# A change to a kernel

A Trainium2 kernel in Tile. Each change is traced through the code before it is run; then its result is given, and at the end why.

## The inputs

From the reference program:

~~~python
D_MODEL = 2048
BATCH = 1
SEQ = 1024
DEPTH = 1
GRID_W = 64
CTX_LEN = 256
D_INNER = D_MODEL
W_A = D_INNER // 2
W_B = D_INNER - W_A
HG_HEADS = 8
HG_DK = W_A // HG_HEADS
HG_DV = W_A // HG_HEADS
ML_HEADS = 4
ML_DH = W_B // ML_HEADS
CHUNK = 64
CONV_K = 3
N_IN = 5 * W_A + 5 * W_B + 4 * ML_HEADS
ALPHA = (2 * DEPTH) ** 0.25
BETA = (8 * DEPTH) ** -0.25
LN_EPS = 1e-5
NORM_EPS = 1e-6
kernel_name = "hymba_hgrn2_mlstm_bidir_dit_block"
_first_inputs = setup_inputs
_narrow_inputs = setup_inputs
~~~

The reference program's inputs, by name, type and shape:

~~~text
x: float32 [1, 1024, 2048]
c: float32 [1, 2048]
ctx: float32 [1, 256, 2048]
c_ctx: float32 [2048]
w_mod: float32 [1, 2048, 6144]
b_mod: float32 [1, 6144]
w_in: float32 [1, 2048, 10256]
conv_w: float32 [1, 3, 3, 2048]
conv_b: float32 [1, 2048]
hg_lb: float32 [2, 2, 1024]
ml_gate_b: float32 [1, 4, 4]
hg_norm_w: float32 [1, 1024]
ml_norm_w: float32 [1, 1024]
w_out: float32 [1, 2048, 2048]
ln_g: float32 [1, 2048]
ln_b: float32 [1, 2048]
~~~

## The kernel

This version passes the check below. Parts that the changes do not touch are left out, as marked.

~~~python
from contextlib import nullcontext
import numpy as np
import concourse.bacc as bacc
import concourse.bass as bass
import concourse.tile as tile
from concourse import mybir
from concourse.bass_utils import run_bass_kernel_spmd
F32 = mybir.dt.float32
F32R = mybir.dt.float32r
U8 = mybir.dt.uint8
AF = mybir.ActivationFunctionType
ALU = mybir.AluOpType
PSUM = bass.MemoryType.PSUM
DRAM = bass.MemoryType.DRAM
D = 2048
NT = 1024
NC = 256
KT = 16
P = 128
# ... lines 20 to 23 left out
CMQ, CMK, CMV, CMO, CMZ, CG = 5120, 6144, 7168, 8192, 9216, 10240
ALPHA = 2.0 ** 0.25
LN_EPS = 1e-5
NORM_EPS = 1e-6
GW = 64
PW = GW + 2
def view(t, off, dims):
    return bass.AP(t.tensor, t.offset + off, [list(t.ap[0])] + [list(d) for d in dims])
class Body:
    def __init__(self, tc, nc, a):
        self.tc, self.nc, self.a = tc, nc, a
# ... lines 35 to 45 stand in the diff
        item = [gen, 0]
        self.sides.append(item)
        return item
    def advance(self, item):
        try:
            item[1] = next(item[0]) or 1
        except StopIteration:
            self.sides.remove(item)
    def tick(self):
        for item in list(self.sides):
            if item not in self.sides:
                continue
            item[1] -= 1
            if item[1] <= 0:
                self.advance(item)
    def finish(self, *items):
        for item in items:
            while item is not None and item in self.sides:
                self.advance(item)
    def run(self):
        tc = self.tc
        with tc.tile_pool(name="const", bufs=1) as self.cp, \
                tc.tile_pool(name="hts", bufs=1) as self.hp, \
# ... lines 69 to 75 stand in the diff
                        self.prelude()
                    with tc.tile_pool(name="ph1", bufs=1) as self.mp:
                        self.phase_ctx()
                with tc.tile_pool(name="ph2", bufs=1) as self.mp:
                    self.phase_mlstm()
                with tc.tile_pool(name="ph3", bufs=1) as self.mp:
                    self.phase_hgrn()
            with tc.tile_pool(name="ph4", bufs=1) as self.mp, \
                    tc.tile_pool(name="pso", bufs=8, space=PSUM) as self.psp:
                self.phase_out()
# ... lines 86 to 92 stand in the diff
        self.nhalf = cp.tile([P, 8], F32, name="nhalf")
        nc.vector.memset(self.nhalf, -0.5)
        self.colv = cp.tile([P, P], F32, name="colv")
        self.cwt = cp.tile([P, 16, 9], F32, name="cwt")
        self.lb = cp.tile([P, 16], F32, name="lb")
        self.oml = cp.tile([P, 16], F32, name="oml")
        self.modc = cp.tile([P, 2, 16, 2], F32, name="modc")
        self.ccol = cp.tile([P, 16], F32, name="ccol")
        self.cols = cp.tile([P, 3, 8, 8], F32, name="gcols")
        self.gbias = cp.tile([64, 2], F32, name="gbias")
# ... lines 103 to 108 left out
        self.m0 = cp.tile([64, 1], F32, name="m0")
        self.ctx_ws = cp.tile([P, 2, 8], F32, name="ctx_ws")
# ... lines 111 to 117 left out
    def vectors(self):
        nc, a, mp = self.nc, self.a, self.mp
# ... lines 120 to 130 left out
        p0 = self.mx()
# ... lines 132 to 137 left out
        p1 = self.mx()
        nc.tensor.transpose(p1[:, 0:P], r1, self.ident)
        nc.vector.tensor_copy(view(self.cwt, 0, [[9, 16]]), self.colv[:, 112:128])
        nc.vector.tensor_copy(view(self.cwt, 1, [[1, 8], [9, 16]]),
                              p1[:, 0:P].rearrange("p (b r) -> p b r", r=16))
        l0 = view(self.colv, 80, [[16, 2], [1, 8]])
        l1 = view(self.colv, 88, [[16, 2], [1, 8]])
        m = mp.tile([P, 2, 8], F32, name="lb_m")
        e0 = mp.tile([P, 2, 8], F32, name="lb_e0")
        e1 = mp.tile([P, 2, 8], F32, name="lb_e1")
        nc.vector.tensor_tensor(out=m, in0=l0, in1=l1, op=ALU.max)
        nc.vector.tensor_tensor(out=e0, in0=l0, in1=m, op=ALU.subtract)
        nc.vector.tensor_tensor(out=e1, in0=l1, in1=m, op=ALU.subtract)
        nc.scalar.activation(out=e0, in_=e0, func=AF.Exp)
        nc.scalar.activation(out=e1, in_=e1, func=AF.Exp)
        nc.vector.tensor_tensor(out=m, in0=e0, in1=e1, op=ALU.add)
        nc.vector.reciprocal(out=m, in_=m)
# ... lines 155 to 161 stand in the diff
            parts = []
            n2 = nk // 2
            if deep:
                free = [f"hh0{i}" for i in range(8)] + [f"hl0{i}" for i in range(8)]
                n = self.wslot
                self.wslot += 1
                raw = self.hp.tile([P, nk, wd], F32, tag=free[n % 4], name=self.nm("wraw"))
                hi = self.hp.tile([P, nk, wd], F32R, tag=free[4 + n % 6], name=self.nm("whi"))
                lo = self.hp.tile([P, nk, wd], F32R, tag=free[10 + n % 6], name=self.nm("wlo"))
                (c0, w), = cols
                nc.sync.dma_start(out=raw, in_=src[k0 * P:(k0 + nk) * P, c0:c0 + w]
                                  .rearrange("(k p) n -> p k n", p=P))
# ... lines 174 to 180 stand in the diff
                                  .rearrange("(k p) n -> p k n", p=P))
                off += w
            for s in range(2):
                hi = self.wp.tile([P, n2, wd], F32R, tag="whi", bufs=3, name=self.nm("whi"))
                lo = self.wp.tile([P, n2, wd], F32R, tag="wlo", bufs=3, name=self.nm("wlo"))
                r = raw[:, s * n2:(s + 1) * n2, :]
                nc.scalar.copy(hi, r)
                nc.vector.tensor_tensor(out=lo, in0=r, in1=hi.bitcast(F32), op=ALU.subtract)
                parts += [(hi[:, i, :], lo[:, i, :]) for i in range(n2)]
        return parts
    def mm3(self, o, hi, lo, xh, xl, start, stop, wst):
        mm = self.nc.tensor.matmul
        if wst:
            mm(o, hi, xh, start=start, stop=False, skip_group_check=True)
            mm(o, hi, xl, start=False, stop=False, skip_group_check=True)
            mm(o, lo, xh, start=False, stop=stop, skip_group_check=True)
        else:
            mm(o, xh, hi, start=start, stop=False, skip_group_check=True)
            mm(o, xh, lo, start=False, stop=False, skip_group_check=True)
            mm(o, xl, hi, start=False, stop=stop, skip_group_check=True)
    def unit_a(self, c0, done, halves=(0, 1)):
        ps = {b: self.pj([P, 512]) for b in halves}
        for kg in range(2):
            parts = self.weights(self.a["w_in"], [(c0, P)], kg * 8, 8)
            for b in halves:
                for kk in range(8):
                    k = kg * 8 + kk
                    self.mm3(ps[b], *parts[kk], *self.xht(k, b), k == 0, k == KT - 1, True)
                    if kk == 3:
                        self.tick()
                if kg == 1:
                    done(b, ps[b])
                self.tick()
    def unit_b(self, cols, done):
        ps = [self.pj([P, 2, 256]) for _ in range(4)]
        for kg in range(4):
            parts = self.weights(self.a["w_in"], cols, kg * 4, 4)
            for b in range(4):
                for kk in range(4):
                    k = kg * 4 + kk
                    xh, xl = self.xht(k, b // 2)
                    for j in range(2):
                        t0 = (b % 2) * 256 + j * P
                        self.mm3(ps[b][:, j, :], *parts[kk], xh[:, t0:t0 + P], xl[:, t0:t0 + P],
                                 k == 0 and j == 0, k == KT - 1, False)
                if kg == 3:
                    done(b, ps[b])
                self.tick()
    def ctx_step(self, ps, kind, c0, kg):
        parts = self.weights(self.a["w_in"], [(c0, 256)], kg * 4, 4)
        for kk in range(4):
            self.ctx_mm(ps, kind, *parts[kk], kg * 4 + kk)
    def ctx_mm(self, ps, kind, hi, lo, k):
        xh, xl = self.cht(k)
        for j in range(2):
            s = slice(j * P, (j + 1) * P)
            first, last = k == 0 and j == 0, k == KT - 1
            if kind == "a":
                self.mm3(ps[:, j, :], hi[:, s], lo[:, s], xh, xl, first, last, True)
            else:
                self.mm3(ps[:, j, :], hi, lo, xh[:, s], xl[:, s], first, last, False)
    def ctx_unit(self, kind, c0, done):
        ps = self.pj([P, 2, 256])
        for kg in range(4):
            self.ctx_step(ps, kind, c0, kg)
            if kg == 3:
                done(ps)
            self.tick()
    def cht(self, k):
        return self.cth[k // 2][:, k % 2, :], self.ctl[k // 2][:, k % 2, :]
    def xht(self, k, b):
        return self.hth[b][k // 2][:, k % 2, :], self.htl[b][k // 2][:, k % 2, :]
    def alloc_ht(self, b):
        self.hth[b] = [self.hp.tile([P, 2, 512], F32R, tag=f"hh{b}{k}", name=self.nm("hh")) for k in range(8)]
        self.htl[b] = [self.hp.tile([P, 2, 512], F32R, tag=f"hl{b}{k}", name=self.nm("hl")) for k in range(8)]
    def prelude(self):
        nc, a, mp = self.nc, self.a, self.mp
        cr = mp.tile([32, P], F32, name="c_rows")
        cs = mp.tile([32, P], F32, name="c_sig")
        with self.tc.high_priority():
            nc.scalar.dma_start(out=cr[0:16], in_=a["c"].rearrange("o (r p) -> (o r) p", p=P))
            nc.scalar.dma_start(out=cr[16:32], in_=a["c_ctx"].rearrange("(r p) -> r p", p=P))
            nc.scalar.dma_start(out=self.ident, in_=a["k_ident"])
            nc.scalar.activation(out=cs, in_=cr, func=AF.Sigmoid)
# ... lines 265 to 285 stand in the diff
        self.alloc_ht(1)
        self.cth = [t[:, :, 256:512] for t in self.hth[1]]
        self.ctl = [t[:, :, 256:512] for t in self.htl[1]]
        xa = []
        for i in range(2):
            xt = [self.hp.tile([P, 1024], F32, tag=f"hh0{i * 2 + s}", name=self.nm("cx")) for s in range(2)]
            for s in range(2):
                nc.scalar.dma_start(out=xt[s], in_=a["ctx"][i * P:(i + 1) * P, s * 1024:(s + 1) * 1024])
            self.ln_norm(xt)
            xa.append(xt)
# ... lines 296 to 340 stand in the diff
        pc = self.mx()
        for j in range(4):
            nc.tensor.matmul(pc[:, j * 2:j * 2 + 2], rows[:, j * P:(j + 1) * P], self.comb,
                             start=True, stop=True)
        dst = self.modc[:, :, 2 * e:2 * e + 2, :]
        nc.vector.tensor_tensor(out=dst, in0=pc[:, 0:8].rearrange("p (c j s) -> p c j s", j=2, s=2),
                                in1=view(self.colv1, 2 * e, [[16, 2], [1, 2], [0, 2]]), op=ALU.add)
    def gate_gen(self):
        nc, a, mp = self.nc, self.a, self.mp
        for u in range(8):
            acc = mp.tile([P, 256], F32, tag="m_bc", bufs=3, name=self.nm("gate_acc"))
            c0 = 2 * D + u * 256
            for kg in range(4):
                with self.tc.high_priority():
                    raw = self.wp.tile([P, 4, 256], F32, tag="wraw", bufs=2, name=self.nm("wraw"))
                    nc.sync.dma_start(out=raw, in_=a["w_mod"][kg * 512:(kg + 1) * 512, c0:c0 + 256]
                                      .rearrange("(k p) n -> p k n", p=P))
                    for kk in range(4):
                        col = self.ccol[:, kg * 4 + kk:kg * 4 + kk + 1]
                        if kg == 0 and kk == 0:
                            nc.vector.tensor_scalar(out=acc, in0=raw[:, kk, :], scalar1=col, scalar2=None,
                                                    op0=ALU.mult)
                        else:
                            nc.vector.scalar_tensor_tensor(out=acc, in0=raw[:, kk, :], scalar=col, in1=acc,
                                                           op0=ALU.mult, op1=ALU.add)
                yield 8
            row = mp.tile([1, 256], F32, tag="m_bc", bufs=3, name=self.nm("gate_row"))
            nc.gpsimd.dma_start(out=row, in_=a["b_mod"][:, c0:c0 + 256])
            pg = self.mx()
# ... lines 370 to 372 left out
    def ln_norm(self, xt):
        nc, mp = self.nc, self.mp
# ... lines 375 to 383 left out
        for t in xt:
            nc.vector.tensor_scalar(out=t, in0=t, scalar1=mv[:, 0:1], scalar2=rs, op0=ALU.subtract, op1=ALU.mult)
    def ln_kp(self, xa, kp, which, hi, lo):
        nc, mp = self.nc, self.mp
        pt = self.mx()
        per = 16 // len(xa[0])
        for kk in range(2):
# ... lines 391 to 394 left out
        raw = mp.tile([P, 2, 256], F32, tag="h_raw", bufs=2, name=self.nm("h_raw"))
        for kk in range(2):
            k = kp * 2 + kk
            sc, sh = self.modc[:, 1, k, which:which + 1], self.modc[:, 0, k, which:which + 1]
            src = pt[:, kk * 256:(kk + 1) * 256]
            if kk == 0:
                nc.vector.tensor_scalar(out=raw[:, kk, :], in0=src, scalar1=sc, scalar2=sh,
                                        op0=ALU.mult, op1=ALU.add)
            else:
                nc.scalar.activation(out=raw[:, kk, :], in_=src, func=AF.Identity, scale=sc, bias=sh)
        nc.scalar.copy(hi, raw)
        (nc.vector if which or kp % 2 else nc.gpsimd).tensor_tensor(out=lo, in0=raw, in1=hi.bitcast(F32), op=ALU.subtract)
    def lat_load(self, i, xa):
        nc, mp = self.nc, self.mp
        for j in range(2):
            xt = mp.tile([P, D], F32, tag="xt", bufs=2, name=self.nm("xt"))
# ... lines 411 to 413 left out
            xa.append([xt])
            yield
    def lat_gen(self, i, xa):
        b, o = i // 2, (i % 2) * 256
        for kp in range(8):
            self.ln_kp(xa, kp, 0, self.hth[b][kp][:, :, o:o + 256], self.htl[b][kp][:, :, o:o + 256])
            yield
    def gates_gen(self, banks, T, ctx):
        nc, mp = self.nc, self.mp
# ... lines 423 to 434 left out
        for bi, ps in enumerate(banks):
            gs = mp.tile([32, 512], F32, tag="g_sb" if ctx else "m_t1", bufs=1 if ctx else 2, name=self.nm("g_sb"))
            nc.scalar.copy(gs[:, :step], ps[0:32, :step])
            for i, dst in ((0, li), (1, lf)):
                pg = self.mx()
# ... lines 440 to 442 left out
                rev = view(dst[32:64], T - 1 - bi * step, [[-1, step]])
                nc.scalar.activation(out=rev, in_=pg[32:64, :step], func=AF.Identity,
                                     bias=self.gbias[32:64, i:i + 1])
            yield
# ... lines 447 to 449 left out
        V.scalar_tensor_tensor(out=t1, in0=t2, scalar=1.0, in1=t1, op0=ALU.subtract, op1=ALU.subtract)
        nc.scalar.activation(out=t2, in_=t2, func=AF.Ln)
        yield
        V.tensor_tensor(out=t2, in0=t2, in1=t1, op=ALU.subtract)
        V.scalar_tensor_tensor(out=lf, in0=lf, scalar=0.0, in1=t2, op0=ALU.min, op1=ALU.subtract)
        nc.gpsimd.memset(t1, 1.0)
        if nch > 1:
            nc.gpsimd.memset(view(t1, 0, [[CH, nch]]), 0.0)
        V.tensor_tensor_scan(out=b, data0=t1, data1=lf, initial=0.0, op0=ALU.mult, op1=ALU.add)
        yield
        V.tensor_tensor_scan(out=m, data0=lf, data1=li, initial=0.0 if ctx else self.m0,
                             op0=ALU.add, op1=ALU.max)
        V.tensor_tensor(out=li, in0=li, in1=b, op=ALU.subtract)
        V.tensor_tensor(out=b, in0=b, in1=m, op=ALU.subtract)
        yield
# ... lines 465 to 471 left out
        V.tensor_tensor(out=w, in0=a3, in1=view(nml, 0, [[1, nch], [0, CH]]), op=ALU.add)
        V.tensor_scalar(out=t1, in0=t1, scalar1=0.0, scalar2=None, op0=ALU.min)
        def natural(dst, src, func, scale=1.0):
            nc.scalar.activation(out=dst[0:32], in_=src[0:32], func=func, scale=scale)
            nc.scalar.activation(out=view(dst[32:64], T - 1, [[-1, T]]), in_=src[32:64], func=func, scale=scale)
        natural(t2, t1, AF.Exp)
        if ctx:
            V.tensor_copy(self.m0, m[:, T - 1:T])
            yield
            pg = self.mx()
            for j in range(2):
                nc.tensor.transpose(pg[:, j * 64:(j + 1) * 64], t2[:, j * P:(j + 1) * P], self.ident[0:64, 0:64])
            V.tensor_copy(view(self.ctx_ws, 0, [[8, 2], [4, 2], [1, 4]]),
                          view(pg, 0, [[64, 2], [32, 2], [1, 4]]))
            return
        yield
# ... lines 488 to 501 left out
        yield
        V.tensor_tensor(out=n3, in0=n3, in1=view(mpv, 0, [[1, nch], [0, CH]]), op=ALU.add)
# ... lines 504 to 506 left out
        for qi, src in enumerate((an, t2, en)):
            yield
            pg = self.mx()
            for c in range(nch):
                nc.tensor.transpose(pg[:, c * 64:(c + 1) * 64], src[:, c * P:(c + 1) * P],
                                    self.ident[0:64, 0:64])
            V.tensor_copy(view(self.cols, qi * 64, [[8, nch], [4, 2], [1, 4]]),
                          view(pg, 0, [[64, nch], [32, 2], [1, 4]]))
    def gates_mm(self, b):
        ps = self.pj([P, 512])
        for k in range(KT):
            xh, xl = self.xht(k, b)
            self.nc.tensor.matmul(ps[0:32, :], self.wg[:, k, :], xh, start=(k == 0), stop=False)
            self.nc.tensor.matmul(ps[0:32, :], self.wg[:, k, :], xl, start=False, stop=(k == KT - 1))
            if k % 6 == 5:
# ... lines 522 to 551 stand in the diff
            if h == 2:
                self.finish(*lat)
                lat = [self.side(self.chain([], self.lat_load(1, xa[1]), self.lat_gen(1, xa[1]),
                                            self.lat_load(2, xa[2]), self.lat_gen(2, xa[2]),
                                            self.lat_load(3, xa[3])))]
            self.ctx_unit("a", CFF + h * P, lambda ps, h=h: fs.append(self.side(self.ctx_f(h, 0, ps))))
            self.ctx_unit("a", CFB + h * P, lambda ps, h=h: fs.append(self.side(self.ctx_f(h, 1, ps))))
            def i_done(ps, h=h):
                self.finish(*fs)
                fs.clear()
                fs.append(self.side(self.ctx_i(h, ps)))
            self.ctx_unit("b", CI + h * P, i_done)
        self.finish(*lat)
        lat = self.side(self.lat_gen(3, xa[3]))
        gb0 = self.gates_mm(0)
        self.finish(*fs)
        self.early = {}
        for c0 in (CMQ, CMQ + P, CMK):
# ... lines 570 to 575 stand in the diff
        kk = mp.tile([P, 2, NC], F32, tag="c_k", name=self.nm("c_k"))
        for j in range(2):
            ch = 8 + h * 2 + j
            pad = mp.tile([P, NC + 2], F32, tag="c_pad", bufs=2, name=self.nm("c_pad"))
            V.memset(pad[:, 0:1], 0.0)
            V.memset(pad[:, NC + 1:NC + 2], 0.0)
            nc.scalar.copy(pad[:, 1:NC + 1], ps[:, j, :])
            acc = mp.tile([P, NC], F32, tag="c_acc", name=self.nm("c_acc"))
            V.tensor_scalar(out=acc, in0=pad[:, 0:NC], scalar1=self.cwt[:, ch, 3:4],
                            scalar2=self.colv[:, 48 + ch:49 + ch], op0=ALU.mult, op1=ALU.add)
            for tap in (1, 2):
                V.scalar_tensor_tensor(out=acc, in0=pad[:, tap:tap + NC], scalar=self.cwt[:, ch, 3 + tap:4 + tap],
                                       in1=acc, op0=ALU.mult, op1=ALU.add)
            sg = mp.tile([P, NC], F32, tag="c_sg", name=self.nm("c_sg"))
            nc.scalar.activation(out=sg, in_=acc, func=AF.Sigmoid)
            V.scalar_tensor_tensor(out=kk[:, j, :], in0=acc, scalar=1.0 / 16.0, in1=sg,
                                   op0=ALU.mult, op1=ALU.mult)
            yield
        yield
        kt = mp.tile([P, 2, 256], F32, tag="c_kt", bufs=2, name=self.nm("c_kt"))
        self.c_kt = getattr(self, "c_kt", {})
        self.c_kt[h] = kt
        pt = self.mx()
        for c in range(2):
            for j in range(2):
                nc.tensor.transpose(pt[:, (c * 2 + j) * P:(c * 2 + j + 1) * P],
                                    kk[:, j, c * P:(c + 1) * P], self.ident)
        nc.scalar.copy(kt, pt.rearrange("p (c n) -> p c n", n=256))
    def ctx_v(self, h, psv):
        nc, mp = self.nc, self.mp
        kt = self.c_kt[h]
        for d in range(2):
            vw = mp.tile([P, 2, 257], F32, tag="c_vw", bufs=2, name=self.nm("c_vw"))
            for c in range(2):
                col = self.ctx_ws[:, c, d * 4 + h:d * 4 + h + 1]
                nc.vector.tensor_scalar(out=vw[:, c, 0:256], in0=psv[:, c, :], scalar1=col,
                                        scalar2=None, op0=ALU.mult)
                nc.vector.tensor_copy(vw[:, c, 256:257], col)
            yield
            for j in range(2):
                pu = self.mx()
                for c in range(2):
                    nc.tensor.matmul(pu[:, 0:257], kt[:, c, j * P:(j + 1) * P], vw[:, c, :],
                                     start=(c == 0), stop=(c == 1))
                st = mp.tile([P, 257], F32, tag="c_st", bufs=2, name=self.nm("c_st"))
                nc.scalar.copy(st, pu[:, 0:257])
                nc.gpsimd.dma_start(out=self.d_ms[h, d, j], in_=st)
                yield
    def ctx_f(self, h, d, ps):
        nc, mp = self.nc, self.mp
        V = nc.vector
        for j in range(2):
            hc = d * 8 + h + j
            f = mp.tile([P, NC], F32, tag="c_f", bufs=2, name=self.nm("c_f"))
# ... lines 630 to 632 left out
            pr = mp.tile([P, NC + 1], F32, tag="c_pr", name=self.nm("c_pr"))
            one = 0 if d == 1 else NC
            V.memset(pr[:, one:one + 1], 1.0)
            if d == 1:
                V.tensor_tensor_scan(out=pr[:, 1:NC + 1], data0=f, data1=f, initial=1.0,
                                     op0=ALU.mult, op1=ALU.min)
                ex = pr[:, 0:NC]
            else:
                rf = view(f, NC - 1, [[-1, NC]])
                V.tensor_tensor_scan(out=view(pr, NC - 1, [[-1, NC]]), data0=rf, data1=rf,
                                     initial=1.0, op0=ALU.mult, op1=ALU.min)
                ex = pr[:, 1:NC + 1]
            kd = mp.tile([P, NC], F32, tag="c_kd", bufs=2, name=self.nm("c_kd"))
            V.tensor_scalar(out=kd, in0=f, scalar1=-1.0, scalar2=1.0, op0=ALU.mult, op1=ALU.add)
            V.tensor_tensor(out=kd, in0=kd, in1=ex, op=ALU.mult)
            yield
            pt = self.mx()
# ... lines 650 to 652 left out
            nc.scalar.copy(kt, pt[:, 0:256].rearrange("p (c n) -> p c n", n=P))
            self.kds[h + j, d] = kt
    def ctx_i(self, h, psv):
        nc, mp = self.nc, self.mp
        v = mp.tile([P, 2, 256], F32, tag="c_v", name=self.nm("c_v"))
        nc.scalar.copy(v, psv)
        yield
        for j in range(2):
            pu = self.mx()
# ... lines 662 to 666 left out
            nc.scalar.copy(st, pu[:, 0:256].rearrange("p (d n) -> p d n", n=P))
            nc.gpsimd.dma_start(out=self.d_hs[h + j].rearrange("d p n -> p d n"), in_=st)
            yield
    def phase_mlstm(self):
        nc, mp = self.nc, self.mp
# ... lines 672 to 674 left out
        for h in range(MH):
            self.mlstm_head(h)
            if h == 0:
                self.gside = self.side(self.gate_gen())
        self.finish(self.tail)
        self.finish(self.gside)
    def mlstm_head(self, h):
        nc, mp = self.nc, self.mp
# ... lines 683 to 688 left out
        def qk(which, j):
            pads = {}
            def done(b, ps):
                if not pads:
                    self.finish(*convs)
                    if which == 0 and j == 0:
                        self.finish(self.tail)
# ... lines 696 to 699 left out
                    nc.gpsimd.memset(view(pad, PW, [[PW, 16], [PW - 1, 2]]), 0.0)
                pad = pads[0]
                nc.scalar.copy(pad[:, 1 + b * 8:9 + b * 8, 1:65], ps.rearrange("p (r w) -> p r w", w=GW))
                pads[b + 1] = True
                if len(pads) == 3:
                    convs[:] = [self.side(self.conv_gen(which, h * 2 + j, j, pad, alloc(which)))]
            return done
        c0 = (CMQ + h * 256, CMK + h * 256)
        if h == 0:
            gg = self.side(self.gates_gen(self.gbanks, NT, False))
        for which in range(2):
# ... lines 711 to 720 left out
            if h == 0 and which == 0:
                self.finish(gg)
        self.finish(*convs[:0])
        sg = self.side(self.chain(convs, self.scores_gen(st)))
        v1 = mp.tile([P, 8, 257], F32, tag="m_v", name=self.nm("m_v"))
        nc.gpsimd.memset(v1[:, :, 256:257], 1.0)
        self.unit_b([(CMV + h * 256, 256)],
                    lambda b, ps: nc.scalar.copy(v1[:, b * 2:b * 2 + 2, 0:256], ps))
        self.finish(sg)
        hs = mp.tile([P, 8, 256], F32, tag="m_kh", name=self.nm("m_h"))
        sw = self.side(self.sweep_gen(h, st, v1, hs))
# ... lines 732 to 749 left out
        self.finish(sw)
        self.tail = self.side(self.my_gen(h, hs))
    def chain(self, items, *gens):
        for it in list(items):
            while it in self.sides:
                yield
        yield
        for gen in gens:
            yield from gen
    def conv_gen(self, which, ch, j, pad, dst):
        nc, mp = self.nc, self.mp
        V = nc.vector
        ch = which * 8 + ch
        for hb in range(2):
            acc = mp.tile([P, 8, GW], F32, tag="m_t1", bufs=2, name=self.nm("m_acc"))
            for tap in range(9):
                dy, dx = tap // 3, tap % 3
                src = pad[:, hb * 8 + dy:hb * 8 + dy + 8, dx:dx + GW]
                wc = self.cwt[:, ch, tap:tap + 1]
                if tap == 0:
                    V.tensor_scalar(out=acc, in0=src, scalar1=wc, scalar2=self.colv[:, 48 + ch:49 + ch],
                                    op0=ALU.mult, op1=ALU.add)
                else:
                    V.scalar_tensor_tensor(out=acc, in0=src, scalar=wc, in1=acc, op0=ALU.mult, op1=ALU.add)
                if tap in (2, 5):
                    yield
# ... lines 776 to 780 left out
            yield
    def scores_gen(self, st):
        nc, mp = self.nc, self.mp
# ... lines 784 to 787 left out
        for g in range(2):
            pt = self.mx()
            for c in range(4):
                cc = (g * 4 + c) * P
                for j in range(2):
                    nc.tensor.matmul(pt[:, c * P:(c + 1) * P], k[:, j, cc:cc + P], q[:, j, cc:cc + P],
                                     start=(j == 0), stop=(j == 1))
            nc.scalar.copy(sc[:, g * 4:g * 4 + 4, :], pt.rearrange("p (c t) -> p c t", t=P))
            yield
        for c2 in range(4):
            pt = self.mx()
            for c in range(2):
                for j in range(2):
                    cc = (c2 * 2 + c) * P
                    nc.tensor.transpose(pt[:, (c * 2 + j) * P:(c * 2 + j + 1) * P], k[:, j, cc:cc + P],
                                        self.ident)
            nc.scalar.copy(kt[:, c2 * 2:c2 * 2 + 2, :], pt.rearrange("p (c n) -> p c n", n=256))
            yield
    def sweep_gen(self, h, st, v1, hs):
        nc, mp = self.nc, self.mp
# ... lines 808 to 810 left out
        for d in range(2):
            t = mp.tile([P, 2, 257], F32, tag=f"m_cn{d}", name=self.nm("m_cn"))
            nc.gpsimd.dma_start(out=t, in_=self.d_ms[h, d].rearrange("j p n -> p j n"))
            cn.append(t)
            t = mp.tile([P, 8], F32, tag=f"m_dec{d}", name=self.nm("m_dec"))
            nc.gpsimd.dma_start(out=t, in_=self.d_dec[d * 32 + h:d * 32 + h + 1, :].to_broadcast([P, 8]))
            dec.append(t)
        def prep(step, d):
# ... lines 819 to 825 left out
            V.scalar_tensor_tensor(out=w, in0=bc[:, 0, :], scalar=self.cols[:, 0, c, ci:ci + 1],
# ... lines 827 to 883 left out
    def put_y(self, pt, scale, gate, yt, r0, g, tag, n):
        nc, mp = self.nc, self.mp
        nc.vector.scalar_tensor_tensor(out=yt, in0=pt, scalar=scale, in1=gate, op0=ALU.mult, op1=ALU.mult)
        hl = []
        for i in range(2):
            hl.append(mp.tile([P, 512], F32R, tag=tag, bufs=n, name=self.nm("yhl")))
# ... lines 890 to 894 left out
        nc, mp = self.nc, self.mp
# ... lines 896 to 906 left out
        nc, mp = self.nc, self.mp
# ... lines 908 to 915 left out
    def hgrn_head(self, h):
        nc, mp = self.nc, self.mp
        V = nc.vector
        T = NT
# ... lines 920 to 924 left out
                st["kk"] = mp.tile([P, 2, T], F32, tag="h_kk", name=self.nm("h_kk"))
# ... lines 926 to 937 left out
                V.tensor_scalar(out=st["kk"][:, d, s], in0=fv, scalar1=-1.0, scalar2=1.0,
                                op0=ALU.mult, op1=ALU.add)
# ... lines 940 to 952 left out
        def z_done(b, ps):
            if not zt:
                self.finish(*turns)
                zt.append(mp.tile([P, T], F32, tag="h_z", name=self.nm("h_z")))
# ... lines 957 to 961 left out
        self.tail = self.side(self.hout_gen(h, st, v, zt[0]))
    def v_gen(self, v, vt, b):
        yield
        pt = self.mx()
        for c in range(4):
            cc = b * 4 + c
            self.nc.tensor.transpose(pt[:, c * P:(c + 1) * P], vt[:, cc * P:(cc + 1) * P], self.ident)
        self.nc.scalar.copy(v[:, b * 4:b * 4 + 4, :], pt.rearrange("p (c t) -> p c t", t=P))
    def levels_gen(self, st):
        nc, mp = self.nc, self.mp
        V = nc.vector
        T = NT
        qq, kk, ff = st["qq"], st["kk"], st["ff"]
        sc = mp.tile([P, T], F32, tag="h_sc", name=self.nm("h_sc"))
        st["sc"] = sc
        def kmix(lv, g):
            B = 1 << lv
            km = mp.tile([P, 512], F32, tag="h_t2", bufs=3, name=self.nm("h_km"))
            nc.scalar.copy(view(km, 0, [[2 * B, 512 // (2 * B)], [B, 2], [1, B]]),
                           view(kk, g * 512, [[2 * B, 512 // (2 * B)], [T + B, 2], [1, B]]))
# ... lines 982 to 985 left out
        def tiles(kms, rhs, n):
            pt = self.mx()
            p3 = pt[:, 0:8 * n].rearrange("p (c t) -> p c t", t=n)
            for c in range(8):
                cc = (c % 4) * P
                for j in range(NQ):
                    q0 = j * TW
                    nc.tensor.matmul(p3[q0:q0 + TW, c, :], kms[c // 4][:, cc + q0:cc + q0 + TW], rhs(c * P, j),
                                     start=True, stop=True, skip_group_check=True)
            return p3
        kss = []
        for g in range(2):
            s = slice(g * 512, (g + 1) * 512)
            ks = mp.tile([P, 512], F32, tag="h_t1", bufs=2, name=self.nm("h_ks"))
            V.tensor_tensor(out=ks, in0=kk[:, 0, s], in1=kk[:, 1, s], op=ALU.add)
            kss.append(ks)
        yield
        p3 = tiles(kss, lambda o, j: qq[:, 0, o + j * TW:o + (j + 1) * TW], TW)
        nc.scalar.copy(scd, p3)
# ... lines 1005 to 1009 left out
        yield
        for lv in range(7):
# ... lines 1012 to 1014 left out
            if 2 * B <= TW:
                p3 = tiles(kms, lambda o, j: view(qq, o + j * TW, [[2 * B, TW // (2 * B)], [T + B, 2], [1, B]]), TW)
            else:
                def other(o, j):
                    t = (j * TW // B ^ 1) * B
                    return view(qq, o + t + (T if t & B else 0), [[1, B]])
                p3 = tiles(kms, other, B)
            for g in range(2):
                o = g * 512
                fk = view(ff, o + T + B, [[2 * B, np_], [-(T + B), 2], [0, B]])
                kv = view(kk, o, dimg)
# ... lines 1026 to 1028 left out
                fq = view(ff, o + B, [[2 * B, np_], [T - B, 2], [0, B]])
                qv = view(qq, o, dimg)
                V.tensor_tensor(out=qv, in0=qv, in1=fq, op=ALU.mult)
                fe = view(ff, o, [[T, 2], [2 * B, np_]])
                fo = view(ff, o + B, [[T, 2], [2 * B, np_]])
                V.tensor_tensor(out=fe, in0=fe, in1=fo, op=ALU.mult)
            if 2 * B <= TW:
                V.copy_predicated(out=scd, mask=view(self.lvl, lv * TW, [[0, 8], [1, TW]]), data=p3)
            else:
                for q0 in range(0, P, B):
                    t = q0 ^ B
                    nc.scalar.copy(s3[q0:q0 + B, :, t:t + B], p3[q0:q0 + B])
            if 2 * B == TW:
                for q0 in range(0, P, TW):
                    nc.scalar.copy(s3[q0:q0 + TW, :, q0:q0 + TW], scd[q0:q0 + TW])
            yield 2
        for d, g in ((0, 0), (1, 1), (0, 1), (1, 0)):
            pt = self.mx()
            for c in range(4):
                cc = (g * 4 + c) * P
                nc.tensor.transpose(pt[:, c * P:(c + 1) * P], kk[:, d, cc:cc + P], self.ident)
            nc.scalar.copy(kk[:, d, g * 512:(g + 1) * 512], pt)
            if (d, g) == (1, 1):
                yield
    def hout_gen(self, h, st, v, zt):
        nc, mp = self.nc, self.mp
        V = nc.vector
        T = NT
        qq, kk, ff, sc = st["qq"], st["kk"], st["ff"], st["sc"]
        S = []
        for d in range(2):
            sa = mp.tile([P, 8, P], F32, tag=f"h_S{d}", name=self.nm("h_S"))
            nc.gpsimd.dma_start(out=sa[:, 0 if d == 0 else 7, :], in_=self.d_hs[h, d])
            S.append(sa)
        yield
        for d, g in ((0, 0), (1, 1), (0, 1), (1, 0)):
            pu = self.mx()
            for c in range(4):
                cc = (g * 4 + c) * P
                nc.tensor.matmul(pu[:, c * P:(c + 1) * P], kk[:, d, cc:cc + P], v[:, g * 4 + c, :],
                                 start=True, stop=True)
            for i in range(4):
# ... lines 1071 to 1074 left out
                V.scalar_tensor_tensor(out=S[d][:, nx, :], in0=S[d][:, c, :],
                                       scalar=view(ff, (1 - d) * T + c * P, [[1, 1]]),
                                       in1=pu[:, (c % 4) * P:(c % 4 + 1) * P], op0=ALU.mult, op1=ALU.add)
            if d == 1:
                yield
        pos = []
        for g in range(2):
            po = self.mx()
            for c in range(4):
                cc = g * 4 + c
                o = po[:, c * P:(c + 1) * P]
                nc.tensor.matmul(o, sc[:, cc * P:(cc + 1) * P], v[:, cc, :], start=True, stop=False)
                nc.tensor.matmul(o, qq[:, 1, cc * P:(cc + 1) * P], S[0][:, cc, :], start=False, stop=False)
                nc.tensor.matmul(o, qq[:, 0, cc * P:(cc + 1) * P], S[1][:, cc, :], start=False, stop=True)
            pos.append(po)
        ys = []
        for g in range(2):
# ... lines 1092 to 1099 left out
            V.tensor_tensor(out=y, in0=po.rearrange("p (c t) -> p c t", t=P), in1=view(ss, 0, [[1, 4], [0, P]]),
                            op=ALU.mult)
            ys.append(y)
        yield 2
        for g in range(2):
            pt = self.mx()
# ... lines 1106 to 1109 left out
            yield
    def phase_out(self):
        nc, a, mp = self.nc, self.a, self.mp
        self.yh = [[None] * 8 for _ in range(2)]
        self.yl = [[None] * 8 for _ in range(2)]
        self.order = [4, 5, 6, 7, 0, 1, 2, 3]
        for b in range(2):
            for i, kp in enumerate(self.order):
                hi = self.hp.tile([P, 2, 512], F32R, tag=f"hh{b}{i}", name=self.nm("yh"))
                lo = self.hp.tile([P, 2, 512], F32R, tag=f"hl{b}{i}", name=self.nm("yl"))
                for p, t in ((0, hi), (1, lo)):
                    nc.gpsimd.dma_start(out=t, in_=self.d_y[p, kp * 256:(kp + 1) * 256, b * 512:(b + 1) * 512]
                                      .rearrange("(k p) t -> p k t", p=P))
                self.yh[b][kp], self.yl[b][kp] = hi, lo
        for t0, n in ((0, 4), (4, 2), (6, 2)):
            self.out_group(t0, n, t0 == 6)
    def out_group(self, t0, n, last):
        nc, a, mp = self.nc, self.a, self.mp
        V = nc.vector
        wd, nu = 512, D // 512
        res = [mp.tile([P, D], F32, tag="res", bufs=4, name=self.nm("res")) for _ in range(n)]
        for i in range(n):
            nc.scalar.dma_start(out=res[i], in_=a["x"][(t0 + i) * P:(t0 + i + 1) * P, :])
        st = [mp.tile([P, nu, 6], F32, tag="o_st", bufs=4, name=self.nm("o_st")) for _ in range(n)]
# ... lines 1134 to 1138 left out
        for u in range(nu):
            c0 = u * wd
            gb = mp.tile([P, wd], F32, tag="o_gb", bufs=2, name=self.nm("o_gb"))
            nc.gpsimd.dma_start(out=gb, in_=self.d_gate[:, c0:c0 + wd].to_broadcast([P, wd]))
            def evac(i, p, u=u, c0=c0, gb=gb):
                rv = res[i][:, c0:c0 + wd]
                t = mp.tile([P, wd], F32, tag="o_t", bufs=2, name=self.nm("o_t"))
# ... lines 1146 to 1150 left out
            self.out_unit(t0, n, c0, wd, evac, last and u == nu - 1)
        if not last:
            self.out_norm(t0, n, last, res, st, nu, range(n))
    def out_norm(self, t0, n, last, res, st, nu, tiles):
        nc, a, mp = self.nc, self.a, self.mp
# ... lines 1156 to 1164 left out
        for q in range(4):
# ... lines 1166 to 1173 left out
            for i in tiles:
# ... lines 1175 to 1182 left out
                else:
                    V.scalar_tensor_tensor(out=rv, in0=rv, scalar=mv[:, 0:1], in1=lg,
                                           op0=ALU.subtract, op1=ALU.mult)
# ... lines 1186 to 1191 left out
    def out_unit(self, t0, n, c0, wd, done, stagger):
        banks = [self.pj([P, wd]) for _ in range(n)]
        ks_all = [k for kp in self.order for k in (2 * kp, 2 * kp + 1)]
        ng = KT // 2
        parts = {}
# ... lines 1197 to 1199 left out
        for kg, b in steps:
            ks = ks_all[kg * 2:kg * 2 + 2]
            if kg not in parts:
                parts[kg] = self.weights(self.a["w_out"], [(c0, wd)], ks[0], 2, t0 >= 4)
            t = (t0 + b) * P
            for kk, k in enumerate(ks):
                yh = self.yh[t // 512][k // 2][:, k % 2, t % 512:t % 512 + P]
                yl = self.yl[t // 512][k // 2][:, k % 2, t % 512:t % 512 + P]
                self.mm3(banks[b], *parts[kg][kk], yh, yl, k == ks_all[0], k == ks_all[-1], False)
            if kg == ng - 1:
                done(b, banks[b])
def constants():
    ident = np.eye(P, dtype=np.float32)
    s = np.arange(P)[:, None]
    t = np.arange(P)[None, :]
    s0, t0 = s % 32, t[:, 0:32]
# ... lines 1216 to 1224 stand in the diff
            for r in range(4):
                sel[(i * 2 + d) * 4 + r, i, d * 32 + r] = 1.0
                sel[16 + (i * 2 + d) * 4 + r, i, d * 32 + r] = 1.0
    return {"k_ident": ident, "k_lvl": lvl, "k_mbias": mb, "k_comb": comb, "k_sel": sel}
def body(tc, nc, **a):
    Body(tc, nc, a).run()
_CONST = constants()
_SHAPES = {"x": (NT, D), "c": (1, D), "ctx": (NC, D), "c_ctx": (D,), "w_mod": (D, 3 * D), "b_mod": (1, 3 * D),
           "w_in": (D, N_IN), "conv_w": (1, 3, 3, D), "conv_b": (1, D), "hg_lb": (2, 2, 1024),
           "ml_gate_b": (1, 4, 4), "hg_norm_w": (1, 1024), "ml_norm_w": (1, 1024), "w_out": (D, D),
           "ln_g": (1, D), "ln_b": (1, D)}
def kernel(**inputs):
    arrays = {n: np.ascontiguousarray(np.asarray(inputs[n]).reshape(s)) for n, s in _SHAPES.items()}
# ... lines 1238 to 1251 left out
    return np.asarray(r.results[0]["out_0_dram"]).reshape(1, NT, D)
~~~

## The check

Each version is built for the chip and then run in the instruction-level simulator with its race detector on. The run must end, and the outputs must be finite and agree with the reference within bounds. A version can fail by a data race, a semaphore race, a deadlock, NaN or inf, wrong values, a read of memory that it has not written, or a refusal by the build. The simulator fills memory that was never written with NaN and refuses most reads of bytes that still belong to an earlier tile. Tile gives a tile its slot at its first write; tiles of one tag take their slots in the order in which the code first writes them, while other ready work may be reordered; a deadlock over slots is found when the kernel is built. The race detector takes semaphore waits and drains, with what follows from them, as order. Queue order serves between TensorE's matmuls and transposes, except in the row-tile case below; on another engine it does not order a compute instruction's write after an earlier compute instruction's read, whatever the distance. It also counts as data races, when nothing orders them, two engines on one PSUM bank and 32-partition quadrant, reads included; two matmuls from different row tiles of one tiling mode into one bank and quadrant; and two Pool instructions in which different Q7 cores both read or both write the same 16 partitions, the cores being counted from each operand's start partition. A wait on an engine's compute instruction covers its earlier compute instructions. Most reads of SBUF or PSUM bytes last written under another tensor's name are refused, padding included.

## Change 1, to the kernel above

~~~diff
--- before.py
+++ after.py
@@ -35,11 +35,15 @@
         self.n = 0
         self.sides = []
         self.wslot = 0
+        self.nmx = 0
+        self.mx3 = False
     def nm(self, s):
         self.n += 1
         return f"{s}_{self.n}"
     def mx(self):
-        return self.psm.tile([P, 512], F32, tag="mx", name=self.nm("mx"))
+        self.nmx += 1
+        tag, bufs = ("mx3", 1) if self.mx3 and self.nmx % 3 == 0 else ("mx", 2)
+        return self.psm.tile([P, 512], F32, tag=tag, bufs=bufs, name=self.nm("mx"))
     def pj(self, shape):
         return self.psp.tile(shape, F32, tag="pj", name=self.nm("pj"))
     def side(self, gen):
@@ -69,7 +73,7 @@
                 tc.tile_pool(name="wts", bufs=1) as self.wp, \
                 tc.tile_pool(name="dr", bufs=1, space=DRAM) as self.dp:
             with tc.tile_pool(name="psp", bufs=5, space=PSUM) as self.psp, \
-                    tc.tile_pool(name="psm", bufs=3, space=PSUM) as self.psm:
+                    tc.tile_pool(name="psm", bufs=2, space=PSUM) as self.psm:
                 self.setup()
                 with tc.tile_pool(name="wgp", bufs=1) as self.gp:
                     with tc.tile_pool(name="ph1a", bufs=1) as self.mp:
@@ -86,7 +90,7 @@
     def setup(self):
         nc, a, cp, dp = self.nc, self.a, self.cp, self.dp
         self.ident = cp.tile([P, P], F32, name="ident")
-        self.comb = cp.tile([4, 2], F32, name="comb")
+        self.comb = cp.tile([P, 2], F32, name="comb")
         nc.gpsimd.dma_start(out=self.comb, in_=a["k_comb"])
         self.ones = cp.tile([P, 1], F32, name="ones")
         nc.vector.memset(self.ones, 1.0)
@@ -155,7 +159,7 @@
         nc.vector.tensor_tensor(out=view(self.lb, 0, [[8, 2], [1, 8]]), in0=e0, in1=m, op=ALU.mult)
         nc.vector.tensor_scalar(out=self.oml, in0=self.lb, scalar1=-1.0, scalar2=1.0,
                                 op0=ALU.mult, op1=ALU.add)
-    def weights(self, src, cols, k0, nk, deep=False, ahead=True):
+    def weights(self, src, cols, k0, nk, deep=False, ahead=True, pool=None):
         nc = self.nc
         wd = sum(w for _, w in cols)
         with self.tc.high_priority() if ahead else nullcontext():
@@ -174,7 +178,10 @@
                 nc.scalar.copy(hi, raw)
                 nc.vector.tensor_tensor(out=lo, in0=raw, in1=hi.bitcast(F32), op=ALU.subtract)
                 return [(hi[:, i, :], lo[:, i, :]) for i in range(nk)]
-            raw = self.wp.tile([P, nk, wd], F32, tag="wraw", bufs=2, name=self.nm("wraw"))
+            if pool is None:
+                raw = self.wp.tile([P, nk, wd], F32, tag="wraw", bufs=2, name=self.nm("wraw"))
+            else:
+                raw = pool.tile([P, nk, wd], F32, tag="praw", bufs=6, name=self.nm("wraw"))
             off = 0
             for c0, w in cols:
                 nc.sync.dma_start(out=raw[:, :, off:off + w], in_=src[k0 * P:(k0 + nk) * P, c0:c0 + w]
@@ -265,21 +272,18 @@
             nc.vector.tensor_tensor(out=cs, in0=cs, in1=cr, op=ALU.mult)
             pc = self.mx()
             nc.tensor.transpose(pc[:, 0:32], cs, self.ident[0:32, 0:32])
-            cc = mp.tile([P, 2, 16], F32, name="c_cols")
-            nc.vector.tensor_copy(cc, pc[:, 0:32].rearrange("p (b r) -> p b r", r=16))
-            ch = mp.tile([P, 16, 4], F32R, name="c_parts")
-            nc.scalar.copy(view(ch, 0, [[2, 2], [4, 16]]), cc)
-            nc.vector.tensor_tensor(out=view(ch, 1, [[2, 2], [4, 16]]), in0=cc,
-                                    in1=view(ch, 0, [[2, 2], [4, 16]]).bitcast(F32), op=ALU.subtract)
-        nc.vector.tensor_copy(self.ccol, cc[:, 0, :])
+            ch = mp.tile([P, 16, 32], F32, name="c_pad32")
+            nc.gpsimd.memset(ch, 0.0)
+            nc.vector.tensor_copy(view(ch, 0, [[1, 2], [32, 16]]), pc[:, 0:32].rearrange("p (b r) -> p b r", r=16))
+        nc.vector.tensor_copy(self.ccol, pc[:, 0:16])
         self.wg = self.gp.tile([P, 16, 32], F32R, name="wg")
         gr = mp.tile([P, 16, 16], F32, name="wg_raw")
         nc.scalar.dma_start(out=gr, in_=a["w_in"][:, CG:CG + 16].rearrange("(k p) n -> p k n", p=P))
         hi, lo = self.wg[:, :, 0:16], self.wg[:, :, 16:32]
         nc.scalar.copy(hi, gr)
         nc.vector.tensor_tensor(out=lo, in0=gr, in1=hi.bitcast(F32), op=ALU.subtract)
-        units = [self.pj([P, 2, 256]) for _ in range(4)]
-        gp = self.pj([P, 512])
+        units = [self.pj([P, 2, 256]) for _ in range(5)]
+        units.append(self.psm.tile([P, 2, 256], F32, tag="mx3", bufs=1, name=self.nm("mx")))
         rows = self.adaln_cols(0, ch)
         self.vectors()
         self.hth, self.htl = [None, None], [None, None]
@@ -296,45 +300,38 @@
         for e in range(9):
             if 0 < e < 8:
                 rows = self.adaln_cols(e, ch)
-            for h in range(2 if e else 0):
+            for h in range(3 if e else 0):
                 k0 = 2 * e - 2
-                parts = self.weights(a["w_in"], [(CMK + h * 256, 256), (CMV + h * 256, 256)], k0, 2, ahead=False)
+                parts = self.weights(a["w_in"], [(CMK + h * 256, 256), (CMV + h * 256, 256)], k0, 2, ahead=False,
+                                     pool=mp)
                 for kk in range(2):
                     hi, lo = parts[kk]
                     for i, kind in enumerate("ab"):
                         s = slice(i * 256, (i + 1) * 256)
                         self.ctx_mm(units[h * 2 + i], kind, hi[:, s], lo[:, s], k0 + kk)
-            for k in (2 * e - 2, 2 * e - 1) if e else ():
-                xh, xl = self.cht(k)
-                nc.tensor.matmul(gp[0:32, 0:256], self.wg[:, k, :], xh, start=(k == 0), stop=False)
-                nc.tensor.matmul(gp[0:32, 0:256], self.wg[:, k, :], xl, start=False, stop=(k == KT - 1))
             if e < 8:
                 self.adaln_mod(e, rows)
                 self.ln_kp(xa, e, 1, self.cth[e], self.ctl[e])
         self.first = units
-        self.first_g = gp
     def adaln_cols(self, e, ch):
         nc, a, mp = self.nc, self.a, self.mp
         ps = self.mx()
         for kp in range(8):
-            raw = self.hp.tile([P, 2, 512], F32, tag=f"hl0{self.wslot % 8}", name=self.nm("am_raw"))
+            tag = (["hl0%d" % i for i in range(8)] + ["hh0%d" % i for i in range(4, 8)])[self.wslot % 12]
             self.wslot += 1
+            raw = self.hp.tile([P, 2, 512], F32, tag=tag, name=self.nm("am_raw"))
             for sec in range(2):
                 c0 = sec * D + e * 256
                 nc.sync.dma_start(out=raw[:, :, sec * 256:(sec + 1) * 256],
                                   in_=a["w_mod"][kp * 256:(kp + 1) * 256, c0:c0 + 256]
                                   .rearrange("(k p) n -> p k n", p=P))
-            hi = mp.tile([P, 2, 512], F32R, tag="am_hi", bufs=5, name=self.nm("am_hi"))
-            lo = mp.tile([P, 2, 512], F32R, tag="am_lo", bufs=5, name=self.nm("am_lo"))
-            nc.scalar.copy(hi, raw)
-            eng = nc.vector
-            eng.tensor_tensor(out=lo, in0=raw, in1=hi.bitcast(F32), op=ALU.subtract)
             for kk in range(2):
                 k = kp * 2 + kk
-                nc.tensor.matmul(ps[0:4, :], ch[:, k, :], hi[:, kk, :], start=(k == 0), stop=False)
-                nc.tensor.matmul(ps[0:4, :], ch[:, k, :], lo[:, kk, :], start=False, stop=(k == KT - 1))
-        rows = mp.tile([4, 512], F32, tag="mod_rows", bufs=2, name=self.nm("mod_rows"))
-        nc.vector.tensor_copy(rows, ps[0:4, :])
+                o = 32 * (k % 4)
+                nc.tensor.matmul(ps[o:o + 32, :], ch[:, k, :], raw[:, kk, :], start=(k < 4), stop=(k >= KT - 4),
+                                 skip_group_check=True)
+        rows = mp.tile([P, 512], F32, tag="mod_rows", bufs=2, name=self.nm("mod_rows"))
+        nc.vector.tensor_copy(rows, ps)
         return rows
     def adaln_mod(self, e, rows):
         nc = self.nc
@@ -522,30 +519,35 @@
                 self.tick()
         return ps
     def phase_ctx(self):
+        nc = self.nc
         self.alloc_ht(0)
-        g = self.side(self.gates_gen([self.first_g], NC, True))
+        gp = self.mx()
+        for k in range(KT):
+            xh, xl = self.cht(k)
+            nc.tensor.matmul(gp[0:32, 0:256], self.wg[:, k, :], xh, start=(k == 0), stop=False)
+            nc.tensor.matmul(gp[0:32, 0:256], self.wg[:, k, :], xl, start=False, stop=(k == KT - 1))
+        g = self.side(self.gates_gen([gp], NC, True))
         ks, vs = {}, {}
         prev = {}
         def k_done(h):
             def f(ps):
-                ks[h] = self.side(self.ctx_k(h, ps))
+                gen = self.ctx_k(h, ps)
+                ks[h] = self.side(self.chain([prev[h - 1]], gen) if h > 1 else gen)
             return f
         def v_done(h):
             def f(ps):
-                self.finish(g, ks[h], prev.get(h))
-                prev[h + 1] = self.side(self.ctx_v(h, ps))
+                prev[h + 1] = self.side(self.chain([i for i in (g, ks[h], prev.get(h)) if i], self.ctx_v(h, ps)))
+                if h == 2:
+                    self.side(self.chain([prev[3]], self.mx3_gen()))
             return f
-        k_done(0)(self.first[0])
-        self.tick()
-        k_done(1)(self.first[2])
-        self.tick()
-        v_done(0)(self.first[1])
-        v_done(1)(self.first[3])
+        for h in range(3):
+            k_done(h)(self.first[h * 2])
+            v_done(h)(self.first[h * 2 + 1])
+            self.tick()
         xa = [[] for _ in range(4)]
         lat = [self.side(self.chain([], self.lat_load(0, xa[0]), self.lat_gen(0, xa[0])))]
-        for h in (2, 3):
-            self.ctx_unit("a", CMK + h * 256, k_done(h))
-            self.ctx_unit("b", CMV + h * 256, v_done(h))
+        self.ctx_unit("a", CMK + 3 * 256, k_done(3))
+        self.ctx_unit("b", CMV + 3 * 256, v_done(3))
         self.kds = {}
         fs = []
         for h in range(0, HH, 2):
@@ -570,6 +572,9 @@
             self.unit_a(c0, lambda b, ps, c0=c0: self.early.__setitem__(c0, ps), (0,))
         self.finish(lat)
         self.gbanks = [gb0, self.gates_mm(1)]
+    def mx3_gen(self):
+        self.mx3 = True
+        yield
     def ctx_k(self, h, ps):
         nc, mp = self.nc, self.mp
         V = nc.vector
@@ -1216,9 +1221,9 @@
     lvl = np.stack([((s0 // (2 * B) == t0 // (2 * B)) & (s0 // B != t0 // B)) for B in (1, 2, 4, 8, 16)],
                    axis=1).astype(np.float32)
     mb = np.stack([np.where(s <= t, 0.0, -1e30), np.where(s >= t, 0.0, -1e30)], axis=1).astype(np.float32)
-    comb = np.zeros((4, 2), np.float32)
-    comb[0:2, 0] = 1.0
-    comb[2:4, 1] = 1.0
+    comb = np.zeros((P, 2), np.float32)
+    comb[0::32, 0] = 1.0
+    comb[1::32, 1] = 1.0
     sel = np.zeros((32, 2, 64), np.float32)
     for i in range(2):
         for d in range(2):
~~~

### Trace

1. Hunks in order.
   - `mx()` counts `nmx` and picks tag `mx` (2 bufs) or `mx3` (1 buf). The `psm` default goes 3 to 2.
   - `comb` becomes [128,2].
   - `weights` gains `pool`, with tag `praw`, 6 bufs.
   - Prelude: `ch` is [P,16,32] F32, zero-padded. `ccol` is copied from `pc`. There are 5 `pj` units plus one `mx3` unit, three heads are accumulated, and `gp` is gone.
   - `adaln_cols`: raw F32 matmuls into four 32-partition strips, twelve raw tags.
   - `phase_ctx`: gate matmuls into an `mx` bank, and `finish` calls replaced by `chain`.
   - `mx3_gen` is new, and the `comb` constant changes.

2. PSUM space. `psp` has 5 banks, `mx` 2 and `mx3` 1, which makes 8. That equals the 5+3 of before.

3. SBUF in `ph1a`. Removed are `am_hi`/`am_lo`: 2 x 5 x 4 KiB = 40 KiB. Added is `praw`: [P,2,512] F32 = 4 KiB x 6 = 24 KiB, and `c_pad32` is 2 KiB. `comb` stays 8 bytes per partition and `mod_rows` 2 KiB. The total shrinks.

4. `ch` values. `view(ch, 0, [[1, 2], [32, 16]])` puts b at column b of block r, so column 0 is `c` and column 1 is `c_ctx`. Columns 2 to 31 are zero from the Pool memset. Memset and copy overlap in bytes, so Tile puts a wait between Pool and Vector. `ccol` from `pc[:, 0:16]` equals the old `cc[:, 0, :]`.

5. The strips. k=0..3 start strips 0, 32, 64, 96, k=4..11 add to them, and k=12..15 carry stop. Do the four `start`s in one bank destroy each other? The Trainium skill's PSUM page says `first_mm` clears the bank only on the quadrants written, and each strip is exactly one quadrant. Each quadrant sees one start, then three adds. The contraction is 128 partitions, so there is no second row tile. An F32 output at q0 up to `P - TW` is already used in `tiles`, with the same kind of column strip. Both operands are F32, a matching pair.

6. Reduction. `rows` copies all of `ps`: 4 x 32 partitions and 512 columns, every one written. `comb[0::32, 0]` and `comb[1::32, 1]` sum rows 0,32,64,96 and rows 1,33,65,97. The other rows are finite zeros. `modc` index s=0 stays latent and s=1 ctx, as the old `comb[0:2,0]`/`comb[2:4,1]` had it. The operand `rows[:, jP:(j+1)P]` is [128,128] against [128,2], so the contraction sizes agree. Whether the input declaration follows the array's shape is in left-out lines.

7. Raw tags. The sequence is hl00..hl07, hh04..hh07, while `xa` uses hh00..hh03, so they are disjoint. `alloc_ht(0)` tiles are first written later, by `lat_gen`, after these in trace order. `wslot` advances 8 per call, 64 in all, as before, so the deep weights start from the same value.

8. Prelude `mx` with two slots. `pc`, then `ps`, is read before the next allocation. `vectors` uses `p0` and `p1`, at most two. The `ln_kp` and `adaln_mod` tiles are each read in the same call. No printed place there holds three.

9. Units. e=1 has k0=0 and e=8 has k0=14; h=2 uses CMK+512 and CMV+512 with `units[4]` (`pj`) and `units[5]` (`mx3`). Each bank gets start only at k=0, j=0, and j=1 then finds clear bits. `self.mx3` stays False, so nobody else asks for the `mx3` slot.

10. `phase_ctx` run by ticks. `gp` is an `mx` tile, written by 32 matmuls and copied at the first advance of `g` in T1, with no other `mx` between. `g` has five printed yields, so it ends about T6. k0: T1 j0, T2 j1, T3 bare yield, T4 `kt`. k1: T2 to T5. v0 chain: passes at T6, `vw` at T7 and T10, ends T13.

11. Could `c_k` (1 buf) deadlock? k1's `kk` write at T2 waits for k0's transposes at T4. Those need k0's j1, traced before k1's work in T2, and an `mx` slot. Earlier `mx` users are only `gp` and `g`'s, independent of k1. k1's `c_acc` j1 waits behind its own j0, and k0 needs no more of that tag. The scheduler takes k0's ready work, so the wait ends.

12. `c_kt` (2 bufs). k2 is chained on `prev[1]` (v0): it wakes T13, j0 T14, j1 T15, `kt` T17. v0 has finished reading kt0. k3 is chained on `prev[2]` (v1, ends about T20), so kt3 comes after kt1's readers. v2 waits for v1 and `ks[2]`, and v3 for v2. No chain item refers forward, so no generator cycle exists. `ctx_ws` and `c_kt[h]` are read only once the chain has seen `g` and `ks[h]` leave.

13. `pj` slots. Last reads traced: u0 T2, u2 T3, u1 T10, u4 T15, u3 T17. K3's tile is first written after T3 (two free), V3's after T7 (u2), CFF's after T11 (u1), CFB's after T15 (u4), and CI's after T19 (u3 or CFF's). At T11 five tiles are live and none is missing. A later `g` by a few yields would make CFF wait for v0's `vw` writes. Those need `ctx_ws`, `psv` and two free `c_vw` slots, nothing of CFF.

14. `mx3` handover. `chain([prev[3]], self.mx3_gen())` waits on v2, which holds `units[5]`. v2's d=1 read is about T24 and its end T27, and the flag is set about T29. The next `mx3` tile has all its predecessor's readers traced. If it were set late, `mx` merely keeps two slots.

15. After the flag, tags run m, m, x, so each later `mx3` tile waits for the one three before it. `hout_gen` holds `po` twice, traced to their reads without a printed yield. Lines 827-883 and 1092-1099 are left out, so any longer hold there is unseen.

16. Tail. v3 ends about T34. The four head pairs alone tick 48 times from T12, so all `ctx_k` and `ctx_v` sides end before `ph1` closes and before the `early` tiles take `pj` slots.

17. Weighing. The riskiest new access is the reuse of `units[5]`'s bank as `mx3`, closed by the chain on `prev[3]`. Next is the four starts in one bank, closed by the quadrant zero region. Slot deadlock is the residual risk, through unseen holds. The forecast is that the version passes.

Verdict before the run: it passes the check (chance of passing: 83 in 100).

### Result

The version passed the check. It also gave the right result on a Trainium2 chip.

## Why change 1 passed

A near version deadlocked:

~~~text
DeadlockException: Deadlock detected!
Tile mx_286_1589 (needed by I-1590, InstMatmult from kernel.py::437) is waiting for a slot of tag 'mx3' of pool 'psm' (bufs=1); all of that tag's slots are held by mx_7_130.
Tile xt_518_2766 (needed by I-2767, InstDMACopy from kernel.py::409) is waiting for a slot of tag 'xt' of pool 'ph1' (bufs=2); all of that tag's slots are held by xt_324_1764, xt_336_1822.
Tile c_kt_334_1815 (needed by I-1821, InstTensorCopy from kernel.py::603) is waiting for a slot of tag 'c_kt' of pool 'ph1' (bufs=2); all of that tag's slots are held by c_kt_311_1698, c_kt_322_1757.
[cut]
~~~

From that version to this one:

~~~diff
--- before.py
+++ after.py
@@ -522,5 +522,4 @@
         nc = self.nc
         self.alloc_ht(0)
-        self.mx3 = True
         gp = self.mx()
         for k in range(KT):
@@ -533,9 +532,12 @@
         def k_done(h):
             def f(ps):
-                ks[h] = self.side(self.ctx_k(h, ps))
+                gen = self.ctx_k(h, ps)
+                ks[h] = self.side(self.chain([prev[h - 1]], gen) if h > 1 else gen)
             return f
         def v_done(h):
             def f(ps):
                 prev[h + 1] = self.side(self.chain([i for i in (g, ks[h], prev.get(h)) if i], self.ctx_v(h, ps)))
+                if h == 2:
+                    self.side(self.chain([prev[3]], self.mx3_gen()))
             return f
         for h in range(3):
@@ -571,4 +573,7 @@
         self.finish(lat)
         self.gbanks = [gb0, self.gates_mm(1)]
+    def mx3_gen(self):
+        self.mx3 = True
+        yield
     def ctx_k(self, h, ps):
         nc, mp = self.nc, self.mp
~~~

The easiest break is the sixth prelude unit, `self.psm.tile([P, 2, 256], F32, tag="mx3", bufs=1, ...)`. It occupies the only `mx3` slot until `ctx_v` for head 2 has scaled it by `self.ctx_ws`, and `gates_gen` produces `ctx_ws`.

The near version set `self.mx3 = True` before `gp = self.mx()`, so every third `mx()` asked for that slot at once. Its message names the cycle: `mx_286_1589`, a matmul, waits for tag `mx3`, held by `mx_7_130`. Counting `nm` calls in the prelude (one `mx`, five `pj`, then this tile) gives number 7, so the holder is `units[5]`. The waiter is a `pg` of `gates_gen`: the message's line 437 is line 440 of the first listing, moved up three lines by the earlier hunks, and it falls just after `pg = self.mx()` in the bank loop. The gates wait for the slot, and the slot waits for the gates.

The passing version sets the flag only in `mx3_gen`, behind `self.chain([prev[3]], ...)`. By then all reads of `units[5]` are traced.

`c_kt_334_1815`, waiting on two held `c_kt` slots, shows a second pressure: unchained, head 2's `kt` comes before the reads of heads 0 and 1. `prev[h - 1]` in `k_done` closes it. Whether the `c_kt` and `xt` waits were faults of their own or followed from `mx3` was not run separately.

The deciding rule is that a slot is free only after its tile's last accessor. It comes from the message and the stated slot rule.

The trace in hindsight. The forecast was right. Step 14 decided it, with step 12 for `c_kt`. Step 14's "the flag is set about T29" recounts to T28: v2 ends T27, the chain spends its bare yield in that same tick, and `mx3_gen` runs at T28. Nothing depends on it. The other tick counts (T13, T20, T27, T34), the 48 ticks, the eight banks, and 40 against 24 + 2 KiB recount correctly. The pass settles the slot doubts of steps 11, 13 and 15 and the four starts of step 5. The chip run agrees. Steps 6, 10 and 15 touched left-out lines: the input declaration, further yields in `gates_gen`, and longer holds.

To carry over. When a long-lived tile is parked in a one-slot tag that a rotating allocator also uses, check that no request for that tag is traced before the tile's last reader, above all a request by the work that this reader depends on.
